# Retention, gated spatial MLP and feed-forward layer step for prompt and samples

A Trainium2 kernel in Tile, and a series of changes to it. Each change is traced through the code, then its result is given.

The kernel computes one layer step for 512 prompt tokens and 8 sample tokens, held as 520 columns with the features on the partitions. Large products are made in product, which takes each fp32 operand already split into a float32r high and low part and adds three float32r matmuls in PSUM. Four retention heads run first, with the sample states streamed through the dec pool; the gated spatial MLP, the output projections and a feed-forward layer of 22 blocks follow. Sync DMAs load the weights, ScalarE and VectorE split them and evacuate PSUM, GpSimd takes some of the elementwise work, and TensorE multiplies. Tracked data dependencies and the release of slots in pools such as big, tmp, wp and psa order the engines.

## The inputs

The reference program's inputs, by name, type and shape:

~~~text
x_prompt: float32 [1, 512, 1024]
x_sample: float32 [8, 1, 1024]
state_ret: float32 [1, 8, 4, 256, 512]
norm_mix_g: float32 [1, 1024]
w_in: float32 [1, 1024, 10240]
w_ret_o: float32 [1, 2048, 1024]
gm_ln_g: float32 [1, 1024]
gm_ln_b: float32 [1, 1024]
gm_ws: float32 [1, 4, 128, 128]
gm_bs: float32 [1, 4, 128]
w_gm_o: float32 [1, 1024, 1024]
w_o: float32 [1, 1024, 1024]
norm_ffn_g: float32 [1, 1024]
w_ffn_in: float32 [1, 1024, 5632]
w_ffn_down: float32 [1, 2816, 1024]
norm_final_g: float32 [1024]
~~~

## The kernel

This version passes the check below.

~~~python
from contextlib import ExitStack
import concourse.bass as bass
import concourse.tile as tile
from concourse import mybir
from concourse._compat import with_exitstack
F32 = mybir.dt.float32
F32R = mybir.dt.float32r
I32 = mybir.dt.int32
AF = mybir.ActivationFunctionType
ALU = mybir.AluOpType
P = 128
D = 1024
KT = D // P
NP = 512
NS = 8
T = NP + NS
HT = T // 2
H = 4
DK = 256
DV = 512
NC = 4
G = 4
FF = 2816
NF = FF // P
PAST = 4096
EPS = 1e-6
SQW = 72
def halves(ap):
    return ap.rearrange("p (a b) -> p a b", a=2)
@with_exitstack
def step_kernel(ctx: ExitStack, tc: tile.TileContext, io):
    nc = tc.nc
    const = ctx.enter_context(tc.tile_pool(name="const", bufs=1))
    wp = ctx.enter_context(tc.tile_pool(name="wp", bufs=2))
    big = ctx.enter_context(tc.tile_pool(name="big", bufs=NBIG))
    tmp = ctx.enter_context(tc.tile_pool(name="tmp", bufs=NTMP))
    small = ctx.enter_context(tc.tile_pool(name="small", bufs=3))
    dram = ctx.enter_context(tc.tile_pool(name="dram", bufs=1, space=bass.MemoryType.DRAM))
    psm = ctx.enter_context(tc.tile_pool(name="psm", bufs=2, space=bass.MemoryType.PSUM))
    psa = ctx.enter_context(tc.tile_pool(name="psa", bufs=4, space=bass.MemoryType.PSUM))
    def ttile(name):
        return tmp.tile([P, T], F32, name=name, tag="tmp")
    def pair(name):
        return big.tile([P, 2, T], F32R, name=name, tag="big")
    def wide(name, dt=F32):
        return big.tile([P, 2, T], dt, name=name, tag="big")
    def flat(t):
        return t.rearrange("p a b -> p (a b)")[:, 0:D]
    def acc_psum(name):
        return psm.tile([P, 2, 512], F32, name=name, tag="mm")
    def aux(name):
        return psa.tile([P, 512], F32, name=name, tag="aux")
    def ev(ps):
        return ps[:, :, 0:HT]
    def split(hi, lo, src, hi_eng=None, lo_eng=None):
        if hi_eng is None:
            nc.scalar.copy(out=hi, in_=src)
        else:
            hi_eng.tensor_copy(out=hi, in_=src)
        (lo_eng or nc.vector).tensor_tensor(out=lo, in0=src, in1=hi.bitcast(F32), op=ALU.subtract)
    def weights(src, n, cuts=(), keep=False):
        raw = wp.tile([P, 8 * P], F32, name="wraw", tag="wraw", bufs=3)
        if keep:
            hi, lo = flat(wide("khi", F32R)), flat(wide("klo", F32R))
        else:
            hi = wp.tile([P, 8 * P], F32R, name="whi", tag="whi")
            lo = wp.tile([P, 8 * P], F32R, name="wlo", tag="wlo")
        at = [0, *cuts, n]
        for a, b in zip(at, at[1:]):
            sl = slice(a * P, b * P)
            nc.sync.dma_start(out=raw[:, sl], in_=src[:, sl])
            split(hi[:, sl], lo[:, sl], raw[:, sl])
        return hi, lo
    def product(ps, w, at, x, first, last, fs=(0, 1)):
        sl = slice(at * P, (at + 1) * P)
        wh, wl = w[0][:, sl], w[1][:, sl]
        for n, (a, k) in enumerate(((wh, 0), (wh, 1), (wl, 0))):
            for f in fs:
                nc.tensor.matmul(
                    (ps[f] if isinstance(ps, list) else ps[:, f])[:, 0:HT], a, x[:, k, f * HT : (f + 1) * HT],
                    start=first and n == 0, stop=last and n == 2,
                )
    def small_rsqrt(v, n, parts=P):
        i0 = small.tile([P, 16], I32, name="rs_i0")[:parts, 0:n]
        y = small.tile([P, 16], I32, name="rs_y")[:parts, 0:n]
        t = small.tile([P, 16], F32, name="rs_t")[:parts, 0:n]
        nc.vector.tensor_scalar(out=i0, in0=v.bitcast(I32), scalar1=1, scalar2=None, op0=ALU.logical_shift_right)
        nc.vector.tensor_scalar(out=y, in0=i0, scalar1=-1.0, scalar2=float(0x5F3759DF), op0=ALU.mult, op1=ALU.add)
        y = y.bitcast(F32)
        for _ in range(3):
            nc.vector.scalar_tensor_tensor(out=t, in0=y, scalar=-0.5, in1=y, op0=ALU.mult, op1=ALU.mult)
            nc.vector.tensor_tensor(out=t, in0=t, in1=v, op=ALU.mult)
            nc.vector.scalar_tensor_tensor(out=y, in0=t, scalar=1.5, in1=y, op0=ALU.add, op1=ALU.mult)
        return y
    def stile(name, dt=F32):
        return tmp.tile([P, T], dt, name=name, tag="stat", bufs=4)
    def rsqrt_table(after):
        one = small.tile([P, 1], F32, name="one", bufs=1)
        nc.scalar.activation(out=one, in_=after[:, 0:1], func=AF.Abs_reciprocal_sqrt)
    def newton_rstd(out, ps, scale, n):
        y, v, t = (stile(f"rr_{x}")[:, 0:n] for x in "yvt")
        nc.vector.tensor_scalar(out=v, in0=ps, scalar1=scale, scalar2=EPS, op0=ALU.mult, op1=ALU.add)
        nc.scalar.activation(out=y, in_=v, func=AF.Abs_reciprocal_sqrt)
        nc.vector.scalar_tensor_tensor(out=t, in0=y, scalar=-0.5, in1=y, op0=ALU.mult, op1=ALU.mult)
        nc.vector.tensor_tensor(out=t, in0=t, in1=v, op=ALU.mult)
        nc.vector.scalar_tensor_tensor(out=out, in0=t, scalar=1.5, in1=y, op0=ALU.add, op1=ALU.mult)
    def row_rstd(out, ps, width):
        y, v, t = (stile(f"rr_{x}") for x in "yvt")
        for f in range(2):
            nc.vector.tensor_scalar(
                out=v[:, f * HT : (f + 1) * HT], in0=ps[f][:, 0:HT], scalar1=1.0 / width, scalar2=EPS,
                op0=ALU.mult, op1=ALU.add,
            )
        nc.scalar.activation(out=y, in_=v, func=AF.Abs_reciprocal_sqrt)
        nc.vector.scalar_tensor_tensor(out=t, in0=y, scalar=-0.5, in1=y, op0=ALU.mult, op1=ALU.mult)
        nc.vector.tensor_tensor(out=t, in0=t, in1=v, op=ALU.mult)
        nc.vector.scalar_tensor_tensor(out=out, in0=t, scalar=1.5, in1=y, op0=ALU.add, op1=ALU.mult)
    def add_square(acc, src, first):
        if first:
            nc.scalar.activation(out=acc, in_=src, func=AF.Square)
        else:
            q = stile("sqr")
            nc.scalar.activation(out=q, in_=src, func=AF.Square)
            nc.gpsimd.tensor_tensor(out=acc, in0=acc, in1=q, op=ALU.add)
    def row_sums(acc):
        pr = [stile(f"sq{x}", F32R) for x in "hl"]
        split(pr[0], pr[1], acc)
        out = []
        for f in range(2):
            ps = aux("ps_ss")
            for k in range(2):
                nc.tensor.matmul(
                    ps[:, 0:HT], ones_r, pr[k][:, f * HT : (f + 1) * HT], start=k == 0, stop=k == 1
                )
            out.append(ps)
        return out
    def scaled_split(pr, src, g):
        nc.scalar.activation(out=pr[:, 0, :], in_=src, func=AF.Copy, scale=g)
        nc.vector.scalar_tensor_tensor(
            out=pr[:, 1, :], in0=src, scalar=g, in1=pr[:, 0, :].bitcast(F32), op0=ALU.mult, op1=ALU.subtract
        )
    ones_r = const.tile([P, P], F32R, name="ones_r")
    nc.vector.memset(ones_r.bitcast(F32), 1.0)
    ones_f = const.tile([P, P], F32, name="ones_f")
    nc.vector.memset(ones_f, 1.0)
    gains = const.tile([P, 3, KT], F32, name="gains")
    nc.gpsimd.dma_start(out=gains, in_=io["gains"])
    def load(name, shape, src):
        t = const.tile(shape, F32, name=name)
        nc.sync.dma_start(out=t, in_=src)
        return t
    rstd = const.tile([P, T], F32, name="rstd")
    sq = const.tile([P, T], F32, name="sq")
    xg = []
    xs = []
    def x_load(kt):
        xs.append(ttile("xt") if kt < 4 else tmp.tile([P, T], F32, name="xt", tag="rope", bufs=4))
        nc.sync.dma_start(out=xs[kt], in_=io["xT"][kt * P : (kt + 1) * P, :])
    def x_split(kt):
        xg.append(pair(f"xg{kt}"))
        scaled_split(xg[kt], xs[kt], gains[:, 0, kt : kt + 1])
        add_square(sq, xs[kt], kt == 0)
    def z_tile(m, name, w=None):
        w = w or weights(io["w_in"][m], KT)
        ps = acc_psum(name)
        for kt in range(KT):
            product(ps, w, kt, xg[kt], kt == 0, kt == KT - 1)
        return ps
    rsqrt_table(ones_f)
    x_load(0)
    w_first = [weights(io["w_in"][0], KT, (2, 4))]
    x_split(0)
    x_load(1)
    x_load(2)
    x_split(1)
    x_split(2)
    w_first.append(weights(io["w_in"][1], KT, (4,)))
    for kt in range(3, KT):
        x_load(kt)
        x_split(kt)
    cos_r = load("cos_r", [P, T], io["cos"])
    sin_r = load("sin_r", [P, T], io["sin"])
    ident = load("ident", [P, P], io["ident"])
    kdec = load("kdec", [P, NC * H], io["kdec"])
    sel = load("sel", [2 * NS, NS], io["sel"])
    def first_stats():
        row_rstd(rstd, row_sums(sq), D)
        nc.vector.tensor_tensor(out=cos_r, in0=cos_r, in1=rstd, op=ALU.mult)
        nc.vector.tensor_tensor(out=sin_r, in0=sin_r, in1=rstd, op=ALU.mult)
    scratch = [dram.tile([NS, NC, P], F32, name=f"vscr{h}") for h in range(H)]
    br = []
    def rotated(base, name, first=False):
        def turns(i, src):
            c, s = (tmp.tile([P, T], F32, name=f"r{x}", tag="rope", bufs=4) for x in "cs")
            nc.vector.tensor_tensor(out=halves(c), in0=src, in1=halves(cos_r), op=ALU.mult)
            nc.vector.tensor_tensor(out=halves(s), in0=src, in1=halves(sin_r), op=ALU.mult)
            return c, s
        if first:
            raw = wide("raw")
            for i in range(2):
                ps = z_tile(base + i, f"{name}{i}", w_first and w_first.pop(0))
                nc.scalar.copy(out=halves(raw[:, i, :]), in_=ev(ps))
            if name == "q":
                first_stats()
            (a, c), (b, d) = (turns(i, halves(raw[:, i, :])) for i in range(2))
        else:
            (a, c), (b, d) = (turns(i, ev(z_tile(base + i, f"{name}{i}"))) for i in range(2))
        out = wide(f"{name}f")
        nc.gpsimd.tensor_tensor(out=out[:, 0, :], in0=a, in1=d, op=ALU.subtract)
        nc.gpsimd.tensor_tensor(out=out[:, 1, :], in0=c, in1=b, op=ALU.add)
        return out
    def gate_out(h, gated):
        for m2 in range(KT // 2):
            w = weights(io["w_ret_o"][h, m2], 8)
            for s in range(2):
                ps = acc_psum("ps_ro")
                for j in range(NC):
                    product(ps, w, 4 * s + j, gated[j], j == 0, j == NC - 1)
                if h == 0:
                    if s == 0:
                        br.append(wide(f"br{m2}"))
                    nc.scalar.copy(out=halves(br[m2][:, s, :]), in_=ev(ps))
                else:
                    dst = halves(br[m2][:, s, :])
                    nc.vector.tensor_tensor(out=dst, in0=ev(ps), in1=dst, op=ALU.add)
    def head(h, prev, dec, qst):
        gamma = 1.0 - 2.0 ** (-5 - h)
        qf = rotated(2 * h, "q", first=h == 0)
        qh, ql = wide("qh", F32R), wide("ql", F32R)
        split(qh[:, :, 0:NP], ql[:, :, 0:NP], qf[:, :, 0:NP])
        qs_hi, qs_lo = (
            qst[:, :, i : i + (NS - 1) * (SQW + 1) + 1 : SQW + 1] for i in (0, NS)
        )
        nc.vector.tensor_copy(out=qs_hi, in_=qf[:, :, NP:T])
        nc.vector.tensor_tensor(out=qs_lo, in0=qf[:, :, NP:T], in1=qs_hi.bitcast(F32), op=ALU.subtract)
        if prev is not None:
            prev.stats()
        kf = rotated(8 + 2 * h, "k", first=h == 0)
        kh, kl = wide("kh", F32R), wide("kl", F32R)
        split(kh[:, :, 0:NP], kl[:, :, 0:NP], kf[:, :, 0:NP])
        ks = small.tile([P, 2, NS], F32, name="ks", bufs=2)
        nc.vector.tensor_scalar(out=ks, in0=kf[:, :, NP:T], scalar1=DK**-0.5, scalar2=None, op0=ALU.mult)
        dtab = const.tile([P, NP], F32, name="dtab")
        nc.sync.dma_start(out=dtab, in_=io["dec"][h])
        kth, ktl = wide("kth", F32R), wide("ktl", F32R)
        def keys_by_token():
            for c2 in range(2):
                ps = aux("ps_kt")
                for cc in range(2):
                    c = 2 * c2 + cc
                    for d in range(2):
                        nc.tensor.transpose(
                            out=ps[:, cc * DK + d * P : cc * DK + (d + 1) * P],
                            in_=kf[:, d, c * P : (c + 1) * P], identity=ident,
                        )
                for cc in range(2):
                    c = 2 * c2 + cc
                    src = ps[:, cc * DK : (cc + 1) * DK]
                    dst = slice(cc * DK, (cc + 1) * DK)
                    g = kdec[:, h * NC + c : h * NC + c + 1]
                    nc.scalar.activation(out=kth[:, c2, dst], in_=src, func=AF.Copy, scale=g)
                    nc.vector.scalar_tensor_tensor(
                        out=ktl[:, c2, dst], in0=src, scalar=g, in1=kth[:, c2, dst].bitcast(F32),
                        op0=ALU.mult, op1=ALU.subtract,
                    )
        sch = wide("sch", F32R), wide("sch2", F32R)
        scl = wide("scl", F32R), wide("scl2", F32R)
        def score(s, k):
            return (sch, scl)[k][s // 2][:, s % 2, 0 : NP - s * P]
        def scores(s):
            n = NP - s * P
            ps = aux("ps_sc")
            i = 0
            for d in range(2):
                for a, b in ((kh, qh), (kh, ql), (kl, qh)):
                    nc.tensor.matmul(
                        ps[:, 0:n], a[:, d, s * P : (s + 1) * P], b[:, d, s * P : NP], start=i == 0, stop=i == 5
                    )
                    i += 1
            st = ttile("sct")
            nc.vector.tensor_tensor(out=st[:, 0:n], in0=ps[:, 0:n], in1=dtab[:, 0:n], op=ALU.mult)
            split(score(s, 0), score(s, 1), st[:, 0:n])
        vt = [wide(f"vt{i}", F32R) for i in range(4)]
        vs = small.tile([P, NC, NS], F32, name="vs", bufs=2)
        def vtile(c, k):
            return vt[2 * (c // 2) + k][:, c % 2, 0:DV]
        def value(j):
            pv = z_tile(16 + 4 * h + j, "ps_v")
            vf = ttile("vf")
            nc.vector.tensor_tensor(out=halves(vf), in0=ev(pv), in1=halves(rstd), op=ALU.mult)
            nc.vector.tensor_copy(out=vs[:, j, :], in_=vf[:, NP:T])
            return vf
        def value_by_token(j, vf):
            ps = aux("ps_vt")
            for c in range(NC):
                nc.tensor.transpose(out=ps[:, c * P : (c + 1) * P], in_=vf[:, c * P : (c + 1) * P], identity=ident)
            for c2 in range(2):
                src = ps[:, c2 * 256 : (c2 + 1) * 256].rearrange("p (a b) -> p a b", a=2)
                hi = vt[2 * c2][:, :, j * P : (j + 1) * P]
                lo = vt[2 * c2 + 1][:, :, j * P : (j + 1) * P]
                split(hi, lo, src)
        if prev is not None:
            gated = prev.gated()
        v0 = value(0)
        v1 = value(1)
        if prev is not None:
            gate_out(h - 1, gated)
        keys_by_token()
        value_by_token(0, v0)
        scores(0)
        scores(1)
        v2 = value(2)
        value_by_token(1, v1)
        scores(2)
        scores(3)
        v3 = value(3)
        value_by_token(2, v2)
        ps = aux("ps_vs")
        nc.tensor.matmul(ps[0 : NC * NS, 0:P], vs.rearrange("p j b -> p (j b)"), ident, start=True, stop=True)
        vrow = small.tile([NC * NS, P], F32, name="vrow", bufs=2)
        nc.scalar.copy(out=vrow, in_=ps[0 : NC * NS, 0:P])
        nc.gpsimd.dma_start(out=scratch[h].rearrange("b j c -> j b c"), in_=vrow)
        gts = []
        def gate(j):
            pg = z_tile(32 + 4 * h + j, "ps_g")
            if j % 2 == 0:
                gts.append(wide("gt"))
            g = gts[-1][:, j % 2, :]
            nc.vector.tensor_tensor(out=halves(g), in0=ev(pg), in1=halves(rstd), op=ALU.mult)
            nc.scalar.activation(out=g, in_=g, func=AF.Silu)
            return g
        def sample(b, pso):
            S = dec.tile([P, 2, DV], F32, name="S", bufs=3)
            nc.sync.dma_start(out=S, in_=io["st"][b, h].rearrange("(a p) v -> p a v", p=P))
            vb = dec.tile([P, DV], F32, name="vb", bufs=2)
            nc.gpsimd.dma_start(out=vb, in_=scratch[h][b].rearrange("j c -> (j c)").partition_broadcast(P))
            for d in range(2):
                kv = dec.tile([P, DV], F32, name="kv", bufs=2)
                nc.scalar.activation(out=kv, in_=vb, func=AF.Copy, scale=ks[:, d, b : b + 1])
                nc.vector.scalar_tensor_tensor(
                    out=S[:, d, :], in0=S[:, d, :], scalar=gamma, in1=kv, op0=ALU.mult, op1=ALU.add
                )
                sh = dec.tile([P, DV], F32R, name="sh", bufs=2)
                sl = dec.tile([P, DV], F32R, name="sl", bufs=2)
                split(sh, sl, S[:, d, :], lo_eng=(nc.vector, nc.gpsimd)[d])
                for x, part in enumerate((sh, sl)):
                    nc.tensor.matmul(
                        pso[0:SQW, :], qst[:, d, b * SQW : (b + 1) * SQW], part,
                        start=b == 0 and d == 0 and x == 0, stop=b == NS - 1 and d == 1 and x == 1,
                    )
            nc.gpsimd.dma_start(out=io["rss"][b, h].rearrange("(a p) v -> p a v", p=P), in_=S)
        of = [wide("of0"), wide("of1")]
        def output(j):
            ps = aux("ps_o")
            i = 0
            for s in range(NC):
                for k, l in ((0, 0), (0, 1), (1, 0)):
                    nc.tensor.matmul(
                        ps[:, s * P : NP], vtile(s, l)[:, j * P : (j + 1) * P], score(s, k),
                        start=i == 0, stop=i == 11,
                    )
                    i += 1
            nc.scalar.copy(out=of[j // 2][:, j % 2, 0:NP], in_=ps)
        def last_state():
            sf = wide("sf")
            for d in range(2):
                ps = aux("ps_s")
                i = 0
                for c in range(NC):
                    ksl = slice((c % 2) * DK + d * P, (c % 2) * DK + (d + 1) * P)
                    for a, l in ((kth, 0), (kth, 1), (ktl, 0)):
                        nc.tensor.matmul(ps, a[:, c // 2, ksl], vtile(c, l), start=i == 0, stop=i == 11)
                        i += 1
                nc.scalar.copy(out=sf[:, d, 0:DV], in_=ps)
            nc.gpsimd.dma_start(out=io["rsp"][h].rearrange("(a p) v -> p a v", p=P), in_=sf[:, :, 0:DV])
        gt = [gate(0)]
        value_by_token(3, v3)
        pso = aux("pso")
        for b in range(2):
            sample(b, pso)
        output(0)
        output(1)
        gt.append(gate(1))
        for b in range(2, 4):
            sample(b, pso)
        output(2)
        output(3)
        gt.append(gate(2))
        for b in range(4, 6):
            sample(b, pso)
        gt.append(gate(3))
        rsqrt_table(gt[3])
        for b in range(6, 8):
            sample(b, pso)
        last_state()
        orow = ttile("orow")[0 : 2 * NS, 0:DV]
        nc.scalar.copy(out=orow, in_=pso[0 : 2 * NS, :])
        ps = aux("ps_ot")
        for j in range(NC):
            nc.tensor.matmul(ps[:, j * NS : (j + 1) * NS], orow[:, j * P : (j + 1) * P], sel, start=True, stop=True)
        for i in range(2):
            nc.vector.tensor_copy(
                out=of[i][:, :, NP:T], in_=ps[:, 2 * i * NS : 2 * (i + 1) * NS].rearrange("p (j b) -> p j b", j=2)
            )
        class Gating:
            def stats(self):
                s, q = stile("oss"), stile("osq")
                nc.scalar.activation(out=s, in_=of[0][:, 0, :], func=AF.Square)
                for j in range(1, NC):
                    if j > 1:
                        q = stile("osq")
                    nc.scalar.activation(out=q, in_=of[j // 2][:, j % 2, :], func=AF.Square)
                    nc.vector.tensor_tensor(out=s, in0=s, in1=q, op=ALU.add)
                self.ro = stile("ro")
                row_rstd(self.ro, row_sums(s), DV)
                for j in range(NC):
                    nc.gpsimd.tensor_tensor(out=gt[j], in0=gt[j], in1=of[j // 2][:, j % 2, :], op=ALU.mult)
            def gated(self):
                out = []
                for j in range(NC):
                    nc.vector.tensor_tensor(out=gt[j], in0=gt[j], in1=self.ro, op=ALU.mult)
                    pr = pair(f"gated{j}")
                    split(pr[:, 0, :], pr[:, 1, :], gt[j])
                    out.append(pr)
                return out
        return Gating()
    gating = None
    with tc.tile_pool(name="dec", bufs=1) as dec:
        qst = dec.tile([P, 2, NS * SQW], F32R, name="qst")
        nc.vector.memset(qst.bitcast(F32), 0.0)
        for h in range(H):
            gating = head(h, gating, dec, qst)
    def sig_gate(m, name, out):
        pa = z_tile(m, name)
        nc.vector.tensor_tensor(out=halves(out), in0=ev(pa), in1=halves(rstd), op=ALU.mult)
        nc.scalar.activation(out=out, in_=out, func=AF.Sigmoid)
    def gmlp(gp):
        def bload(name, shape, src):
            t = gp.tile(shape, F32, name=name)
            nc.gpsimd.dma_start(out=t, in_=src.partition_broadcast(P))
            return t
        lng = bload("lng", [P, D], io["lng"])
        lnb = bload("lnb", [P, D], io["lnb"])
        bst = bload("bst", [P, G * P], io["bs"])
        ws00 = bload("ws00", [P, 2 * G], io["ws00"])
        wst = gp.tile([P, G, P], F32, name="wst")
        nc.gpsimd.dma_start(out=wst, in_=io["wsT"])
        nc.gpsimd.affine_select(
            out=wst, in_=wst, compare_op=ALU.is_ge, fill=0.0, base=0, pattern=[[0, G], [1, P]], channel_multiplier=-1
        )
        wsh = gp.tile([P, G, P], F32R, name="wsh")
        wsl = gp.tile([P, G, P], F32R, name="wsl")
        split(wsh, wsl, wst)
        gvt = [flat(wide(f"gvt{c}")) for c in range(NC)]
        gvs = gp.tile([NS, D], F32, name="gvs")
        for j in range(KT):
            pv = z_tile(56 + j, "ps_gv")
            t = ttile("gvf")
            nc.vector.tensor_tensor(out=halves(t), in0=ev(pv), in1=halves(rstd), op=ALU.mult)
            nc.scalar.activation(out=t, in_=t, func=AF.Gelu_apprx_tanh)
            ps = aux("ps_gvt")
            for c in range(NC):
                nc.tensor.transpose(out=ps[:, c * P : (c + 1) * P], in_=t[:, c * P : (c + 1) * P], identity=ident)
            ps2 = aux("ps_gvs")
            nc.tensor.matmul(ps2[0:NS, 0:P], t[:, NP:T], ident, start=True, stop=True)
            for c in range(NC):
                eng = nc.scalar.copy if c % 2 else nc.vector.tensor_copy
                eng(out=gvt[c][:, j * P : (j + 1) * P], in_=ps[:, c * P : (c + 1) * P])
            nc.scalar.copy(out=gvs[:, j * P : (j + 1) * P], in_=ps2[0:NS, 0:P])
            if j == 0:
                gating.stats()
            if j == 2:
                gated = gating.gated()
            if j == 4:
                gate_out(H - 1, gated)
        def layer_norm(v, parts):
            st = small.tile([P, 2, 6], F32, name="bst6", bufs=2)
            mv = small.tile([P, 2], F32, name="mv", bufs=2)
            for i in range(2):
                nc.vector.bn_stats(out=st[:parts, i, :], in_=v[:, i * 512 : (i + 1) * 512])
            nc.vector.bn_aggr(out=mv[:parts], in_=st[:parts].rearrange("p a b -> p (a b)"))
            ve = small.tile([P, 1], F32, name="ve", bufs=2)
            nc.vector.tensor_scalar(out=ve[:parts], in0=mv[:parts, 1:2], scalar1=EPS, scalar2=None, op0=ALU.add)
            r = small_rsqrt(ve[:parts], 1, parts)
            nc.vector.tensor_scalar(
                out=v, in0=v, scalar1=mv[:parts, 0:1], scalar2=r, op0=ALU.subtract, op1=ALU.mult
            )
            nc.gpsimd.tensor_tensor(out=v, in0=v, in1=lng[:parts], op=ALU.mult)
            nc.gpsimd.tensor_tensor(out=v, in0=v, in1=lnb[:parts], op=ALU.add)
        def ret_gate(i):
            s = ttile("sa")
            sig_gate(64 + i, "ps_ar", s)
            dst = br[i // 2][:, i % 2, :]
            nc.gpsimd.tensor_tensor(out=dst, in0=dst, in1=s, op=ALU.mult)
        mixed = [wide(f"mix{i}") for i in range(KT // 2)]
        layer_norm(gvs, NS)
        nc.gpsimd.dma_start(out=io["gmv"], in_=gvs)
        for c in range(NC):
            ret_gate(2 * c)
            ret_gate(2 * c + 1)
            layer_norm(gvt[c], P)
            hi, lo = flat(wide("gvh", F32R)), flat(wide("gvl", F32R))
            split(hi, lo, gvt[c])
            for j2 in range(2):
                ps = aux("ps_mix")
                for jj in range(4):
                    j = 4 * j2 + jj
                    fs = slice(j * P, (j + 1) * P)
                    for n, (a, b) in enumerate(((hi, wsh), (hi, wsl), (lo, wsh))):
                        nc.tensor.matmul(
                            ps[:, jj * P : (jj + 1) * P], a[:, fs], b[:, j // 2, :], start=n == 0, stop=n == 2
                        )
                for i in range(2):
                    g = 2 * j2 + i
                    nc.vector.tensor_tensor(
                        out=mixed[g][:, :, c * P : (c + 1) * P],
                        in0=ps[:, i * 256 : (i + 1) * 256].rearrange("p (a t) -> p a t", a=2),
                        in1=bst[:, g * P : (g + 1) * P].unsqueeze(1).to_broadcast([P, 2, P]), op=ALU.add,
                    )
        ps = aux("ps_gst")
        for j in range(KT):
            nc.tensor.matmul(
                ps[:, j * NS : (j + 1) * NS], gvs[:, j * P : (j + 1) * P], ident[0:NS, 0:NS], start=True, stop=True
            )
        for j in range(KT):
            g = j // 2
            nc.vector.tensor_scalar(
                out=mixed[g][:, j % 2, NP:T], in0=ps[:, j * NS : (j + 1) * NS], scalar1=ws00[:, g : g + 1],
                scalar2=ws00[:, G + g : G + g + 1], op0=ALU.mult, op1=ALU.add,
            )
        gm = []
        for j in range(KT):
            pu = z_tile(48 + j, "ps_gu")
            u = ttile("gu")
            nc.vector.tensor_tensor(out=halves(u), in0=ev(pu), in1=halves(rstd), op=ALU.mult)
            nc.scalar.activation(out=u, in_=u, func=AF.Gelu_apprx_tanh)
            nc.gpsimd.tensor_tensor(out=u, in0=u, in1=mixed[j // 2][:, j % 2, :], op=ALU.mult)
            pr = pair(f"gm{j}")
            split(pr[:, 0, :], pr[:, 1, :], u)
            gm.append(pr)
        return gm
    with tc.tile_pool(name="gp", bufs=1) as gp:
        gm = gmlp(gp)
    sg = [wide(f"sg{i}") for i in range(KT // 2)]
    for i in range(KT):
        sig_gate(72 + i, "ps_ag", sg[i // 2][:, i % 2, :])
    rsqrt_table(sg[-1][:, 1, :])
    mm = []
    for i in range(KT):
        w = weights(io["w_gm_o"][i], KT)
        ps = acc_psum("ps_gm")
        for kt in range(KT):
            product(ps, w, kt, gm[kt], kt == 0, kt == KT - 1)
        s = ttile("ms")
        nc.vector.tensor_tensor(out=halves(s), in0=ev(ps), in1=halves(sg[i // 2][:, i % 2, :]), op=ALU.mult)
        nc.gpsimd.tensor_tensor(out=s, in0=s, in1=br[i // 2][:, i % 2, :], op=ALU.add)
        pr = pair(f"m{i}")
        split(pr[:, 0, :], pr[:, 1, :], s)
        mm.append(pr)
    hs = []
    hg = []
    sq = const.tile([P, T], F32, name="sq")
    for i in range(KT):
        xt = ttile("xr")
        nc.sync.dma_start(out=xt, in_=io["xT"][i * P : (i + 1) * P, :])
        w = weights(io["w_o"][i], KT)
        ps = acc_psum("ps_wo")
        for kt in range(KT):
            product(ps, w, kt, mm[kt], kt == 0, kt == KT - 1)
        if i % 2 == 0:
            hs.append(wide(f"h{i // 2}"))
        hi = hs[i // 2][:, i % 2, :]
        nc.vector.tensor_tensor(out=halves(hi), in0=ev(ps), in1=halves(xt), op=ALU.add)
        pr = pair(f"hg{i}")
        scaled_split(pr, hi, gains[:, 1, i : i + 1])
        hg.append(pr)
        add_square(sq, hi, i == 0)
    def ffn_tile(m, name):
        w = weights(io["w_ffn_in"][m], KT)
        ps = acc_psum(name)
        for kt in range(KT):
            product(ps, w, kt, hg[kt], kt == 0, kt == KT - 1)
        return ps
    fp = ctx.enter_context(tc.tile_pool(name="fp", bufs=1))
    rstd = const.tile([P, T], F32, name="rstd")
    act = []
    a = None
    for i in range(NF):
        pg = ffn_tile(i, "ps_fg")
        if i == 0:
            row_rstd(rstd, row_sums(sq), D)
            sq = const.tile([P, T], F32, name="sq")
        a = ttile("fa")
        nc.vector.tensor_tensor(out=halves(a), in0=ev(pg), in1=halves(rstd), op=ALU.mult)
        nc.scalar.activation(out=a, in_=a, func=AF.Silu)
        pu = ffn_tile(NF + i, "ps_fu")
        b = ttile("fb")
        nc.vector.tensor_tensor(out=halves(b), in0=ev(pu), in1=halves(rstd), op=ALU.mult)
        nc.gpsimd.tensor_tensor(out=a, in0=a, in1=b, op=ALU.mult)
        pr = fp.tile([P, 2, T], F32R, name=f"act{i}") if i < NFP else pair(f"act{i}")
        split(pr[:, 0, :], pr[:, 1, :], a)
        act.append(pr)
    def down_weights(i, keep=False):
        for k0 in range(0, NF, 8):
            n = min(8, NF - k0)
            yield weights(io["w_ffn_down"][i][:, k0 * P : (k0 + n) * P], n, keep=keep), k0, n
    def down(ps, blocks, fs=(0, 1)):
        for w, k0, n in blocks:
            for k in range(k0, k0 + n):
                product(ps, w, k - k0, act[k], k == 0, k == NF - 1, fs)
    rsqrt_table(a)
    hn = []
    for i in range(KT - 1):
        ps = acc_psum("ps_fd")
        down(ps, down_weights(i))
        hi = hs[i // 2][:, i % 2, :]
        nc.vector.tensor_tensor(out=halves(hi), in0=ev(ps), in1=halves(hi), op=ALU.add)
        add_square(sq, hi, i == 0)
        nc.scalar.activation(out=hi, in_=hi, func=AF.Copy, scale=gains[:, 2, i : i + 1])
        hn.append(hi)
    i = KT - 1
    hi = hs[i // 2][:, i % 2, :]
    ps = [aux(f"ps_fd{f}") for f in range(2)]
    blocks = list(down_weights(i, keep=True))
    for f in range(2):
        down(ps, blocks, (f,))
        cols = slice(f * HT, (f + 1) * HT)
        nc.vector.tensor_tensor(out=hi[:, cols], in0=ps[f][:, 0:HT], in1=hi[:, cols], op=ALU.add)
        q = ttile("sq")[:, 0:HT]
        nc.scalar.activation(out=q, in_=hi[:, cols], func=AF.Square)
        st = aux("ps_ss")
        nc.tensor.matmul(st[:, 0:HT], ones_f, sq[:, cols], start=True, stop=False)
        nc.tensor.matmul(st[:, 0:HT], ones_f, q, start=False, stop=True)
        r = ttile("r3")[:, 0:HT]
        newton_rstd(r, st[:, 0:HT], 1.0 / D, HT)
        nc.vector.scalar_tensor_tensor(
            out=hi[:, cols], in0=hi[:, cols], scalar=gains[:, 2, i : i + 1], in1=r, op0=ALU.mult, op1=ALU.mult
        )
        for k in range(KT - 1):
            y = hn[k][:, cols]
            eng = nc.gpsimd if k % 3 == 2 else nc.vector
            eng.tensor_tensor(out=y, in0=y, in1=r, op=ALU.mult)
        for k in range(KT // 2):
            nc.sync.dma_start(
                out=io["yT"].rearrange("(k a p) t -> k p a t", p=P, a=2)[k][:, :, cols], in_=hs[k][:, :, cols]
            )
NBIG = 26
NTMP = 5
NFP = 8
def kernel(**inputs):
    import numpy as np
    import concourse.bacc as bacc
    from concourse.bass_utils import run_bass_kernel_spmd
    f = np.float32
    a = {k: np.asarray(v) for k, v in inputs.items()}
    def blocks(w, kt):
        k, m = w.shape
        return np.ascontiguousarray(w.reshape(kt, P, m // P, P).transpose(2, 1, 0, 3)).reshape(m // P, P, kt * P)
    arrays = {
        "xT": np.ascontiguousarray(np.concatenate([a["x_prompt"][0], a["x_sample"][:, 0]], 0).T),
        "st": np.ascontiguousarray(a["state_ret"][0]),
        "w_in": blocks(a["w_in"][0], KT),
        "w_ret_o": np.ascontiguousarray(
            a["w_ret_o"][0].reshape(H, NC, P, 4, 2, P).transpose(0, 3, 2, 4, 1, 5)
        ).reshape(H, 4, P, 8 * P),
        "w_gm_o": blocks(a["w_gm_o"][0], KT),
        "w_o": blocks(a["w_o"][0], KT),
        "w_ffn_in": blocks(a["w_ffn_in"][0], KT),
        "w_ffn_down": blocks(a["w_ffn_down"][0], NF),
        "gains": np.ascontiguousarray(
            np.stack([a["norm_mix_g"][0], a["norm_ffn_g"][0], a["norm_final_g"]]).reshape(3, KT, P).transpose(2, 0, 1)
        ),
        "lng": np.ascontiguousarray(a["gm_ln_g"][0]),
        "lnb": np.ascontiguousarray(a["gm_ln_b"][0]),
        "wsT": np.ascontiguousarray(a["gm_ws"][0].transpose(2, 0, 1)),
        "bs": np.ascontiguousarray(a["gm_bs"][0]).reshape(-1),
        "ws00": np.concatenate([a["gm_ws"][0, :, 0, 0], a["gm_bs"][0, :, 0]]),
    }
    inv = (10000.0 ** (-(np.arange(DK // 2) / (DK // 2)))).astype(f)
    pos = np.concatenate([np.arange(NP), np.full(NS, PAST)]).astype(f)
    ang = (pos[None, :] * inv[:, None]).astype(np.float64)
    arrays["cos"] = np.cos(ang).astype(f)
    arrays["sin"] = np.sin(ang).astype(f)
    gam = 1.0 - 2.0 ** (-5.0 - np.arange(H))
    diff = np.arange(NP)[None, :] - np.arange(P)[:, None]
    arrays["dec"] = np.where(diff >= 0, gam[:, None, None] ** np.maximum(diff, 0)[None], 0.0).astype(f) * f(DK**-0.5)
    age = NP - 1 - (np.arange(NC)[None, None, :] * P + np.arange(P)[:, None, None])
    arrays["kdec"] = ((gam[None, :, None] ** age) * DK**-0.5).astype(f).reshape(P, H * NC)
    arrays["ident"] = np.eye(P, dtype=f)
    arrays["sel"] = np.concatenate([np.eye(NS, dtype=f)] * 2)
    outs = {"yT": (D, T), "rsp": (H, DK, DV), "rss": (NS, H, DK, DV), "gmv": (NS, D)}
    nc = bacc.Bacc("TRN2", target_bir_lowering=False, num_devices=1)
    io = {k: nc.dram_tensor(f"in_{k}", v.shape, F32, kind="ExternalInput").ap() for k, v in arrays.items()}
    io |= {k: nc.dram_tensor(f"out_{k}", s, F32, kind="ExternalOutput").ap() for k, s in outs.items()}
    with tile.TileContext(nc, schedule_with_timeline_sim=True) as tc:
        step_kernel(tc, io)
    res = run_bass_kernel_spmd(nc, [{f"in_{k}": v for k, v in arrays.items()}], core_ids=[0]).results[0]
    y = res["out_yT"]
    return (
        np.ascontiguousarray(y[:, 0:NP].T)[None],
        np.ascontiguousarray(y[:, NP:T].T)[:, None],
        res["out_rsp"][None, None],
        res["out_rss"][None],
        res["out_gmv"][None, :, None],
    )
~~~

## The check

Each version is built for the chip and then run in the instruction-level simulator with its race detector on. The run must end, and the outputs must be finite and agree with the reference within bounds. A version can fail by a data race (a PSUM bank conflict among them), a semaphore race, a deadlock, NaN or inf, wrong values, a read of memory that it has not written, or a refusal by the build. The simulator fills memory that was never written with NaN and refuses most reads of bytes that still belong to an earlier tile. Tile gives a tile its slot at its first write; tiles of one tag take their slots in the order in which the code first writes them, while other ready work may be reordered; a deadlock over slots is found when the kernel is built.

## Change 1, to the kernel above

~~~diff
--- before.py
+++ after.py
@@ -77,7 +77,7 @@
         for n, (a, k) in enumerate(((wh, 0), (wh, 1), (wl, 0))):
             for f in fs:
                 nc.tensor.matmul(
-                    (ps[f] if isinstance(ps, list) else ps[:, f])[:, 0:HT], a, x[:, k, f * HT : (f + 1) * HT],
+                    ps[:, f, 0:HT], a, x[:, k, f * HT : (f + 1) * HT],
                     start=first and n == 0, stop=last and n == 2,
                 )
     def small_rsqrt(v, n, parts=P):
@@ -94,9 +94,9 @@
         return y
     def stile(name, dt=F32):
         return tmp.tile([P, T], dt, name=name, tag="stat", bufs=4)
-    def rsqrt_table(after):
+    def rsqrt_table():
         one = small.tile([P, 1], F32, name="one", bufs=1)
-        nc.scalar.activation(out=one, in_=after[:, 0:1], func=AF.Abs_reciprocal_sqrt)
+        nc.scalar.activation(out=one, in_=ones_f[:, 0:1], func=AF.Abs_reciprocal_sqrt)
     def newton_rstd(out, ps, scale, n):
         y, v, t = (stile(f"rr_{x}")[:, 0:n] for x in "yvt")
         nc.vector.tensor_scalar(out=v, in0=ps, scalar1=scale, scalar2=EPS, op0=ALU.mult, op1=ALU.add)
@@ -153,31 +153,30 @@
     sq = const.tile([P, T], F32, name="sq")
     xg = []
     xs = []
+    xw = []
     def x_load(kt):
-        xs.append(ttile("xt") if kt < 4 else tmp.tile([P, T], F32, name="xt", tag="rope", bufs=4))
+        if kt % 2 == 0:
+            xw.append(wide("xw"))
+        xs.append(xw[-1][:, kt % 2, :])
         nc.sync.dma_start(out=xs[kt], in_=io["xT"][kt * P : (kt + 1) * P, :])
-    def x_split(kt):
-        xg.append(pair(f"xg{kt}"))
-        scaled_split(xg[kt], xs[kt], gains[:, 0, kt : kt + 1])
-        add_square(sq, xs[kt], kt == 0)
     def z_tile(m, name, w=None):
         w = w or weights(io["w_in"][m], KT)
         ps = acc_psum(name)
         for kt in range(KT):
             product(ps, w, kt, xg[kt], kt == 0, kt == KT - 1)
         return ps
-    rsqrt_table(ones_f)
+    rsqrt_table()
     x_load(0)
     w_first = [weights(io["w_in"][0], KT, (2, 4))]
-    x_split(0)
     x_load(1)
     x_load(2)
-    x_split(1)
-    x_split(2)
     w_first.append(weights(io["w_in"][1], KT, (4,)))
     for kt in range(3, KT):
         x_load(kt)
-        x_split(kt)
+    for kt in range(KT):
+        xg.append(pair(f"xg{kt}"))
+        scaled_split(xg[kt], xs[kt], gains[:, 0, kt : kt + 1])
+        add_square(sq, xs[kt], kt == 0)
     cos_r = load("cos_r", [P, T], io["cos"])
     sin_r = load("sin_r", [P, T], io["sin"])
     ident = load("ident", [P, P], io["ident"])
@@ -389,7 +388,7 @@
         for b in range(4, 6):
             sample(b, pso)
         gt.append(gate(3))
-        rsqrt_table(gt[3])
+        rsqrt_table()
         for b in range(6, 8):
             sample(b, pso)
         last_state()
@@ -544,7 +543,7 @@
     sg = [wide(f"sg{i}") for i in range(KT // 2)]
     for i in range(KT):
         sig_gate(72 + i, "ps_ag", sg[i // 2][:, i % 2, :])
-    rsqrt_table(sg[-1][:, 1, :])
+    rsqrt_table()
     mm = []
     for i in range(KT):
         w = weights(io["w_gm_o"][i], KT)
@@ -584,7 +583,6 @@
     fp = ctx.enter_context(tc.tile_pool(name="fp", bufs=1))
     rstd = const.tile([P, T], F32, name="rstd")
     act = []
-    a = None
     for i in range(NF):
         pg = ffn_tile(i, "ps_fg")
         if i == 0:
@@ -600,19 +598,24 @@
         pr = fp.tile([P, 2, T], F32R, name=f"act{i}") if i < NFP else pair(f"act{i}")
         split(pr[:, 0, :], pr[:, 1, :], a)
         act.append(pr)
-    def down_weights(i, keep=False):
+    def down(i, ps):
+        ws = []
         for k0 in range(0, NF, 8):
             n = min(8, NF - k0)
-            yield weights(io["w_ffn_down"][i][:, k0 * P : (k0 + n) * P], n, keep=keep), k0, n
-    def down(ps, blocks, fs=(0, 1)):
-        for w, k0, n in blocks:
-            for k in range(k0, k0 + n):
-                product(ps, w, k - k0, act[k], k == 0, k == NF - 1, fs)
-    rsqrt_table(a)
+            w = weights(io["w_ffn_down"][i][:, k0 * P : (k0 + n) * P], n, keep=i == KT - 1)
+            ws += [(w, k) for k in range(n)]
+            if i < KT - 1:
+                for k in range(k0, k0 + n):
+                    product(ps, *ws[k], act[k], k == 0, k == NF - 1)
+        if i == KT - 1:
+            for f in range(2):
+                for k in range(NF):
+                    product(ps, *ws[k], act[k], k == 0, k == NF - 1, (f,))
+    rsqrt_table()
     hn = []
     for i in range(KT - 1):
         ps = acc_psum("ps_fd")
-        down(ps, down_weights(i))
+        down(i, ps)
         hi = hs[i // 2][:, i % 2, :]
         nc.vector.tensor_tensor(out=halves(hi), in0=ev(ps), in1=halves(hi), op=ALU.add)
         add_square(sq, hi, i == 0)
@@ -620,12 +623,11 @@
         hn.append(hi)
     i = KT - 1
     hi = hs[i // 2][:, i % 2, :]
-    ps = [aux(f"ps_fd{f}") for f in range(2)]
-    blocks = list(down_weights(i, keep=True))
+    ps = acc_psum("ps_fd")
+    down(i, ps)
     for f in range(2):
-        down(ps, blocks, (f,))
         cols = slice(f * HT, (f + 1) * HT)
-        nc.vector.tensor_tensor(out=hi[:, cols], in0=ps[f][:, 0:HT], in1=hi[:, cols], op=ALU.add)
+        nc.vector.tensor_tensor(out=hi[:, cols], in0=ps[:, f, 0:HT], in1=hi[:, cols], op=ALU.add)
         q = ttile("sq")[:, 0:HT]
         nc.scalar.activation(out=q, in_=hi[:, cols], func=AF.Square)
         st = aux("ps_ss")
~~~

The x tiles are loaded into xw tiles in big and split in a later loop, rsqrt_table loses its argument, and down collects ws and accumulates the last output in one acc_psum tile. Two things are to be checked: whether big has slots for xw and xg until scaled_split and add_square have read, and whether ws[k] and ps[:, f] give each product its right weight block and bank.

x_load takes an xw tile at kt = 0, 2, 4 and 6, and two DMAs fill its halves. The later loop takes xg0 to xg7, so 12 of big's 26 slots are in use and none of these first writes waits. An xw slot is released after all its accessors, which include scaled_split and add_square of both halves. Those write only xg, sq and stat tiles, so they wait for no later tile of big, and the four slots return.

NF = 22 gives blocks of 8, 8 and 6. `ws += [(w, k) for k in range(n)]` puts the block and its local column at index k0 + k, and product slices it by `at * P`, so act[k] meets its own weights. For i = 7 the kept blocks take 6 tiles of big beside 4 hs and 14 act, 24 of 26. ps is [P, 2, 512] F32, so ps[:, f] is 2,048 bytes, one bank, with its own start at k = 0. rsqrt_table() reads the memset ones_f and writes only `one`.

Verdict: it passes the check.

Result: the version passed the check.

## Change 2, on top of change 1

~~~diff
--- before.py
+++ after.py
@@ -154,11 +154,15 @@
     xg = []
     xs = []
     xw = []
-    def x_load(kt):
+    def x_tile(kt):
         if kt % 2 == 0:
             xw.append(wide("xw"))
-        xs.append(xw[-1][:, kt % 2, :])
-        nc.sync.dma_start(out=xs[kt], in_=io["xT"][kt * P : (kt + 1) * P, :])
+        xt = xw[-1][:, kt % 2, :]
+        nc.sync.dma_start(out=xt, in_=io["xT"][kt * P : (kt + 1) * P, :])
+        pr = pair(f"xg{kt}")
+        scaled_split(pr, xt, gains[:, 0, kt : kt + 1])
+        xg.append(pr)
+        xs.append(xt)
     def z_tile(m, name, w=None):
         w = w or weights(io["w_in"][m], KT)
         ps = acc_psum(name)
@@ -166,16 +170,14 @@
             product(ps, w, kt, xg[kt], kt == 0, kt == KT - 1)
         return ps
     rsqrt_table()
-    x_load(0)
+    x_tile(0)
     w_first = [weights(io["w_in"][0], KT, (2, 4))]
-    x_load(1)
-    x_load(2)
+    x_tile(1)
+    x_tile(2)
     w_first.append(weights(io["w_in"][1], KT, (4,)))
     for kt in range(3, KT):
-        x_load(kt)
+        x_tile(kt)
     for kt in range(KT):
-        xg.append(pair(f"xg{kt}"))
-        scaled_split(xg[kt], xs[kt], gains[:, 0, kt : kt + 1])
         add_square(sq, xs[kt], kt == 0)
     cos_r = load("cos_r", [P, T], io["cos"])
     sin_r = load("sin_r", [P, T], io["sin"])
~~~

The load and scaled_split of each x tile are merged into x_tile, while the add_square calls stay in a loop after all the tiles. Two things are to be checked: whether each xw tile keeps its slot until add_square has read both halves, and whether big has a free slot at every first write when xw and xg tiles are taken in the new order.

Each half of an xw tile is written by one DMA in x_tile. scaled_split reads it and writes both halves of pr; add_square reads it through xs[kt] and writes sq or a stat tile. A slot is released only after every accessor of its tile, and the last accessor of an xw tile is the add_square for its odd kt. Both halves therefore keep raw x through both reads. The additions into sq depend on each other and finish before row_sums(sq) reads it.

The first writes in big now run xw, xg0, xg1, xw, xg2, xg3, xw, xg4, xg5, xw, xg6, xg7. That is 4 + 8 = 12 of 26 slots, so each finds one free, and 14 remain for raw and the head's tiles. The xw slots come back after add_square, which needs only xs, sq and, from kt = 1 on, one of four stat slots per square, each freed by its GpSimd addition. `xg.append(pr)` runs once per x_tile in the order kt = 0 to 7, so xg[kt] in z_tile is the right pair.

Verdict: it passes the check.

Result: the version passed the check.

## Change 3, on top of change 2

~~~diff
--- before.py
+++ after.py
@@ -604,8 +604,7 @@
         ws = []
         for k0 in range(0, NF, 8):
             n = min(8, NF - k0)
-            w = weights(io["w_ffn_down"][i][:, k0 * P : (k0 + n) * P], n, keep=i == KT - 1)
-            ws += [(w, k) for k in range(n)]
+            ws += [(weights(io["w_ffn_down"][i][:, k0 * P : (k0 + n) * P], n), k) for k in range(n)]
             if i < KT - 1:
                 for k in range(k0, k0 + n):
                     product(ps, *ws[k], act[k], k == 0, k == NF - 1)
~~~

The weights call in down moves inside the list comprehension, so it runs once per k, and the keep argument is no longer passed. Two things are to be checked: whether the matmuls can free the two whi and wlo slots for each later weights call in a block, and whether for the last output both f passes can read every ws tile under those same slots.

The comprehension calls weights 8, 8 and 6 times per output, and each call takes one of 3 wraw slots and one of 2 whi and 2 wlo slots. For i < KT - 1 the block's products follow, and product k reads ws[k] once. TensorE's next product always needs the oldest set, whose slots then pass to the next call. These blocks drain through two slots.

For i = KT - 1 all 22 sets are made first, and `for f in range(2)` reads each ws[k] in both passes. Sets 0 and 1 hold both whi slots. Products 0 and 1 of pass f = 0 run, and product 2 needs set 2, whose split waits for a whi slot. Set 0 is released only after product 0 of pass f = 1, which stands in the code behind products 2 to 21 of pass f = 0. Sets 2, 3 and 4 meanwhile hold all three wraw slots unsplit, and set 5 waits to load. Nothing can advance.

Verdict: it deadlocks.

Result: the version deadlocked.

~~~text
DeadlockException: Deadlock detected!
Tile whi_13643 (needed by I-13646, InstTensorCopy from kernel.py::57) is waiting for a slot of tag 'whi' (without tag= or offset=, a tile's tag is its name) of pool 'wp' (bufs=2); all of that tag's slots are held by whi_13631, whi_13637.
Tile wraw_13660 (needed by I-13663, InstDMACopy from kernel.py::71) is waiting for a slot of tag 'wraw' (without tag= or offset=, a tile's tag is its name) of pool 'wp' (bufs=3); all of that tag's slots are held by wraw_13642, wraw_13648, wraw_13654.
If the tiles on a line above must be live at the same time, raise bufs= for their tag or give some of them another tag.
  line 698, in kernel: with tile.TileContext(nc, schedule_with_timeline_sim=True) as tc:
~~~

## Change 4, on top of change 2

~~~diff
--- before.py
+++ after.py
@@ -58,13 +58,10 @@
         else:
             hi_eng.tensor_copy(out=hi, in_=src)
         (lo_eng or nc.vector).tensor_tensor(out=lo, in0=src, in1=hi.bitcast(F32), op=ALU.subtract)
-    def weights(src, n, cuts=(), keep=False):
+    def weights(src, n, cuts=()):
         raw = wp.tile([P, 8 * P], F32, name="wraw", tag="wraw", bufs=3)
-        if keep:
-            hi, lo = flat(wide("khi", F32R)), flat(wide("klo", F32R))
-        else:
-            hi = wp.tile([P, 8 * P], F32R, name="whi", tag="whi")
-            lo = wp.tile([P, 8 * P], F32R, name="wlo", tag="wlo")
+        hi = wp.tile([P, 8 * P], F32R, name="whi", tag="whi")
+        lo = wp.tile([P, 8 * P], F32R, name="wlo", tag="wlo")
         at = [0, *cuts, n]
         for a, b in zip(at, at[1:]):
             sl = slice(a * P, b * P)
@@ -394,7 +391,7 @@
         for b in range(6, 8):
             sample(b, pso)
         last_state()
-        orow = ttile("orow")[0 : 2 * NS, 0:DV]
+        orow = small.tile([2 * NS, DV], F32, name="orow", bufs=1)
         nc.scalar.copy(out=orow, in_=pso[0 : 2 * NS, :])
         ps = aux("ps_ot")
         for j in range(NC):
@@ -435,6 +432,8 @@
         pa = z_tile(m, name)
         nc.vector.tensor_tensor(out=halves(out), in0=ev(pa), in1=halves(rstd), op=ALU.mult)
         nc.scalar.activation(out=out, in_=out, func=AF.Sigmoid)
+    def flat(t):
+        return t.rearrange("p a b -> p (a b)")[:, 0:D]
     def gmlp(gp):
         def bload(name, shape, src):
             t = gp.tile(shape, F32, name=name)
@@ -604,8 +603,7 @@
         ws = []
         for k0 in range(0, NF, 8):
             n = min(8, NF - k0)
-            w = weights(io["w_ffn_down"][i][:, k0 * P : (k0 + n) * P], n, keep=i == KT - 1)
-            ws += [(w, k) for k in range(n)]
+            ws += [(weights(io["w_ffn_down"][i][:, k0 * P : (k0 + n) * P], n), k) for k in range(n)]
             if i < KT - 1:
                 for k in range(k0, k0 + n):
                     product(ps, *ws[k], act[k], k == 0, k == NF - 1)
~~~

The keep path of weights is removed, down calls weights inside its comprehension, orow moves to the small pool, and flat is defined again before gmlp. Two things are to be checked: whether every ws tile can get a whi and wlo slot and hold it until its last product, and whether the SBUF pools fit together with orow in its own slot.

weights now always takes hi and lo from the tags whi and wlo, two slots each, and the comprehension calls it 22 times for the last output. `for f in range(2)` reads ws[0] in pass f = 0 and again in pass f = 1. Product 2 of the first pass needs a third whi tile, but sets 0 and 1 hold both slots until pass f = 1, which stands behind it. That is a deadlock over slots, and slots are handed out on leaving the TileContext.

Pools are placed earlier, while step_kernel runs. big takes 26 × 4,160 = 108,160 bytes per partition, tmp 27,040, wp 28,672, const 12,096 and small 2,272 without orow: 178,240. dec needs 4,608 + 12,288 + 4 × 4,096 = 33,280. Of about 208 KiB usable, only about 1,300 bytes are left over. `small.tile([2 * NS, DV], F32, name="orow", bufs=1)` adds 512 × 4 = 2,048, and removing the keep path shrinks no pool. dec does not fit, and the build stops there first.

Verdict: the build refuses it.

Result: the version was refused by the build.

~~~text
ValueError: Not enough space for pool "dec" with 32.5 kb per partition, max_allocated=0 in MemoryType.SB. There was 31.78125 kb per partition left
  Pool allocated at kernel.py:426
  line 698, in kernel: step_kernel(tc, io)
~~~

## Change 5, on top of change 1

~~~diff
--- before.py
+++ after.py
@@ -153,12 +153,13 @@
     sq = const.tile([P, T], F32, name="sq")
     xg = []
     xs = []
-    xw = []
     def x_load(kt):
-        if kt % 2 == 0:
-            xw.append(wide("xw"))
-        xs.append(xw[-1][:, kt % 2, :])
+        xs.append(ttile("xt") if kt < 4 else tmp.tile([P, T], F32, name="xt", tag="rope", bufs=4))
         nc.sync.dma_start(out=xs[kt], in_=io["xT"][kt * P : (kt + 1) * P, :])
+    def x_split(kt):
+        xg.append(pair(f"xg{kt}"))
+        scaled_split(xg[kt], xs[kt], gains[:, 0, kt : kt + 1])
+        add_square(sq, xs[kt], kt == 0)
     def z_tile(m, name, w=None):
         w = w or weights(io["w_in"][m], KT)
         ps = acc_psum(name)
~~~

The x tiles return from xw tiles in big to the tmp and rope tags, and a function x_split is defined beside the existing split loop. Two things are to be checked: whether the eight xt tiles all find slots in tmp and rope while scaled_split and add_square come later, and whether xg receives exactly one pair per kt in order.

x_load takes kt = 0 to 3 from tag tmp, which has NTMP = 5 slots, and kt = 4 to 7 from tag rope, with bufs=4. All eight loads stand before the split loop and use 4 of 5 and 4 of 4 slots, so no load waits for a split. Each xt tile is released after its scaled_split and add_square. The next takers of rope are the four products in turns for the first q, and they wait for the reads of xs[4] to xs[7]. Those reads need gains, an xg slot, sq and a stat slot, and none of these comes from rope, so the wait ends.

The startup lines call x_load(0), x_load(1), x_load(2) and x_load(kt) for 3 to 7, which append eight entries to xs in order. `xg.append(pair(f"xg{kt}"))` then runs in `for kt in range(KT):`, once per kt, followed by scaled_split and add_square with xs[kt]. The eight pairs take 8 of 26 slots of big, and z_tile's xg[kt] meets the pair made from rows kt * P onwards.

Verdict: it passes the check.

Result: the version passed the check.

## Change 6, to the kernel above

~~~diff
--- before.py
+++ after.py
@@ -600,19 +600,24 @@
         pr = fp.tile([P, 2, T], F32R, name=f"act{i}") if i < NFP else pair(f"act{i}")
         split(pr[:, 0, :], pr[:, 1, :], a)
         act.append(pr)
-    def down_weights(i, keep=False):
+    def down(i, ps):
+        ws = []
         for k0 in range(0, NF, 8):
             n = min(8, NF - k0)
-            yield weights(io["w_ffn_down"][i][:, k0 * P : (k0 + n) * P], n, keep=keep), k0, n
-    def down(ps, blocks, fs=(0, 1)):
-        for w, k0, n in blocks:
-            for k in range(k0, k0 + n):
-                product(ps, w, k - k0, act[k], k == 0, k == NF - 1, fs)
+            w = weights(io["w_ffn_down"][i][:, k0 * P : (k0 + n) * P], n, keep=i == KT - 1)
+            ws += [(w, k) for k in range(n)]
+            if i < KT - 1:
+                for k in range(k0, k0 + n):
+                    product(ps, *ws[k], act[k], k == 0, k == NF - 1)
+        if i == KT - 1:
+            for f in range(2):
+                for k in range(NF):
+                    product(ps, *ws[k], act[k], k == 0, k == NF - 1, (f,))
     rsqrt_table(a)
     hn = []
     for i in range(KT - 1):
         ps = acc_psum("ps_fd")
-        down(ps, down_weights(i))
+        down(i, ps)
         hi = hs[i // 2][:, i % 2, :]
         nc.vector.tensor_tensor(out=halves(hi), in0=ev(ps), in1=halves(hi), op=ALU.add)
         add_square(sq, hi, i == 0)
@@ -621,9 +626,8 @@
     i = KT - 1
     hi = hs[i // 2][:, i % 2, :]
     ps = [aux(f"ps_fd{f}") for f in range(2)]
-    blocks = list(down_weights(i, keep=True))
+    down(i, ps)
     for f in range(2):
-        down(ps, blocks, (f,))
         cols = slice(f * HT, (f + 1) * HT)
         nc.vector.tensor_tensor(out=hi[:, cols], in0=ps[f][:, 0:HT], in1=hi[:, cols], op=ALU.add)
         q = ttile("sq")[:, 0:HT]
~~~

The generator down_weights and the old down are replaced by one down that collects ws and, for the last output, issues both f passes before the evacuation loop. Two things are to be checked: whether ws[k] pairs each act[k] with its own weight block and column, and whether big and psa have slots for the kept khi and klo tiles and both ps_fd tiles throughout.

NF = 22 gives k0 = 0, 8 and 16 with n = 8, 8 and 6. After each block `ws += [(w, k) for k in range(n)]` has stored the block and its local column, so ws[k] for a global k is the block that holds k with column k − k0. product slices it as `at * P` to `(at + 1) * P` and multiplies by act[k]. For i < KT - 1 the products of a block follow its weights call, so two whi and wlo slots suffice.

For the last output the three blocks take 3 × 2 khi and klo tiles of big. hs holds 4 slots and act8 to act21 hold 14, so 24 of 26 are used and every block stays through both passes. ps is a list of two aux tiles, each one bank, and product takes `ps[f]`. Both tiles stay until their evacuation into hi[:, cols], and each trip then takes one `aux("ps_ss")`: 2 + 2 slots of psa's 4. Each evacuation waits for the stop matmul at k = 21 of its own pass.

Verdict: it passes the check.

Result: the version passed the check.
